# A change to a kernel

A Trainium2 kernel in raw Bass for eight cores. Each change is traced through the code before it is run; then its result is given, and at the end why.

## The inputs

From the reference program:

~~~python
D_MODEL = 1024
BATCH = 1
SEQ = 1024
DEPTH = 1
HEAD_DIM = 64
N_Q_HEADS = 8
N_KV_HEADS = 2
Q_PER_KV = N_Q_HEADS // N_KV_HEADS
ATTN_WIDTH = N_Q_HEADS * HEAD_DIM
KV_WIDTH = N_KV_HEADS * HEAD_DIM
WINDOW = 128
BLOCK = 128
ROPE_THETA = 500000.0
ROT_DIM = HEAD_DIM // 4
POOL_WINDOWS = (2, 4, 8, 16)
N_POOL_GROUPS = len(POOL_WINDOWS)
POOL_WIDTH = D_MODEL - ATTN_WIDTH
POOL_GROUP_WIDTH = POOL_WIDTH // N_POOL_GROUPS
MIX_WIDTH = ATTN_WIDTH + POOL_WIDTH
IN_PROJ_WIDTH = ATTN_WIDTH + 2 * KV_WIDTH + POOL_WIDTH
D_FF = 2816
FFN_RESIDUAL_WEIGHT = 0.5
LN_EPS = 1e-5
DEEPNORM_ALPHA = (2.0 * DEPTH) ** 0.25
DEEPNORM_BETA = (8.0 * DEPTH) ** -0.25
N_SUBLAYERS = 3
ADA_WIDTH = 3 * N_SUBLAYERS * D_MODEL
NEG_INF = -1e30
kernel_name = "hymba_swa_sink_multiscale_pool_macaron_deepnorm_adaln"
_drawn_inputs = setup_inputs
def setup_inputs(seed: int = 0) -> dict:
    key = jax.random.key(seed)
    ks = jax.random.split(key, 24)
    L, D = DEPTH, D_MODEL
    def nrm(k, shape, scale):
        return jax.random.normal(k, shape, jnp.float32) * scale
    v_cols = jnp.ones((IN_PROJ_WIDTH,), jnp.float32).at[
        ATTN_WIDTH + KV_WIDTH:ATTN_WIDTH + 2 * KV_WIDTH].set(DEEPNORM_BETA)
    return {
        "x": nrm(ks[0], (BATCH, SEQ, D), 1.0),
        "c": nrm(ks[1], (BATCH, D), 1.0),
        "w_ada": nrm(ks[2], (L, D, ADA_WIDTH), 0.1 * D ** -0.5),
        "b_ada": nrm(ks[3], (L, ADA_WIDTH), 0.01),
        "ffn1_w1": nrm(ks[4], (L, D, D_FF), D ** -0.5),
        "ffn1_w3": nrm(ks[5], (L, D, D_FF), D ** -0.5),
        "ffn1_w2": nrm(ks[6], (L, D_FF, D), DEEPNORM_BETA * D_FF ** -0.5),
        "ln1_g": 1.0 + nrm(ks[7], (L, D), 0.05),
        "ln1_b": nrm(ks[8], (L, D), 0.05),
        "w_in": nrm(ks[9], (L, D, IN_PROJ_WIDTH), D ** -0.5) * v_cols,
        "b_in": nrm(ks[10], (L, IN_PROJ_WIDTH), 0.01),
        "attn_sinks": nrm(ks[11], (L, N_Q_HEADS), 0.5),
        "w_pool": nrm(ks[12], (L, N_POOL_GROUPS, POOL_GROUP_WIDTH, POOL_GROUP_WIDTH), POOL_GROUP_WIDTH ** -0.5),
        "pool_scale": 1.0 + nrm(ks[13], (L, POOL_WIDTH), 0.1),
        "w_out": nrm(ks[14], (L, MIX_WIDTH, D), DEEPNORM_BETA * MIX_WIDTH ** -0.5),
        "b_out": nrm(ks[15], (L, D), 0.01),
        "ln2_g": 1.0 + nrm(ks[16], (L, D), 0.05),
        "ln2_b": nrm(ks[17], (L, D), 0.05),
        "ffn2_w1": nrm(ks[18], (L, D, D_FF), D ** -0.5),
        "ffn2_w3": nrm(ks[19], (L, D, D_FF), D ** -0.5),
        "ffn2_w2": nrm(ks[20], (L, D_FF, D), DEEPNORM_BETA * D_FF ** -0.5),
        "ln3_g": 1.0 + nrm(ks[21], (L, D), 0.05),
        "ln3_b": nrm(ks[22], (L, D), 0.05),
    }
def setup_inputs(seed=0):
    import zlib
    import numpy as np
    out = dict(_drawn_inputs(seed))
    spreads = {}
    factors = {'b_ada': 8.0, 'b_in': 21.408, 'attn_sinks': 30.059, 'b_out': 7.036}
    for name, (base, spread) in spreads.items():
        noise = np.random.default_rng([zlib.crc32(name.encode()), seed]).standard_normal(out[name].shape)
        drawn = base * np.exp(spread * noise) if base else spread * noise
        out[name] = __import__('jax').numpy.asarray(drawn.astype(out[name].dtype))
    for name, factor in factors.items():
        out[name] = (out[name] * factor).astype(out[name].dtype)
    return out
~~~

## The kernel

This version passes the check below. Parts that the changes do not touch are left out, as marked.

~~~python
import concourse.bass as bass
from concourse import mybir
from contextlib import ExitStack
NCORES = 8
P = 128
D = 1024
S = 1024
KC = D // P
H = 512
FF = 2816
BLOCKS = FF // (2 * P)
HEAD = 64
NH = 8
PER_KV = 4
IN_W = 1280
WIN = (2, 4, 8, 16)
ALPHA = 2.0 ** 0.25
EPS = 1e-5
PREV, OWN = 0, 1
ZA, ZB, ZC = BLOCKS, BLOCKS + 1, BLOCKS + 2
G0 = BLOCKS + 3
PANELS = G0 + BLOCKS
Z_COLS = {ZA: (0, 512), ZB: (512, 512), ZC: (1024, 256)}
Z_K, Z_V, Z_Q = 0, 128, 512
Z_POOL = (256, 384, 1024, 1152)
Z_PREV_W = 768
GATINGS = [(b, tile) for b in range(BLOCKS - 2) for tile in (PREV, OWN)]
GATINGS += [(b, tile) for tile in (PREV, OWN) for b in (BLOCKS - 2, BLOCKS - 1)]
E2 = len(GATINGS)
FIRST = 2
FRONT = 2 * FIRST
BUSY = range(FIRST, BLOCKS - 2)
GROUPS = H // P
EARLY = 4
SH1, SC1, GT1, SH2, SC2, GT2, SH3, SC3, GT3 = range(9)
LAST_W2 = (2 * BLOCKS - 2, 2 * BLOCKS - 1)
LATE = (GT1, SH2, SC2, GT2, SH3, SC3, GT3)
GATES = (GT1, GT2, GT3)
PIECES = EARLY + 2 * len(LATE)
def unit_half(a):
    return LATE[(a - EARLY) // 2], (a - EARLY) % 2
def pieces_of(unit):
    return EARLY + 2 * (LATE.index(unit) + 1)
TAKE = {
    ("A", 2, 0): 4, ("A", 3, 1): 2, ("A", 4, 1): 2, ("A", 4, 2): 4, ("A", 5, 0): 1, ("A", 5, 1): 2, ("A", 5, 2): 2, ("A", 6, 0): 3, ("A", 6, 2): 3,
    ("A", 7, 1): 2, ("A", 8, 0): 3, ("A", 8, 1): 1, ("A", 8, 2): 3, ("T", 0): 5, ("T", 1): 2, ("T", 4): 1, ("B", 0): 2, ("B", 1): 3,
    ("B", 2): 3, ("C", 2, 0): 1, ("C", 2, 1): 1, ("C", 3, 1): 1, ("C", 4, 0): 1, ("C", 9, 0): 2, ("C", 9, 1): 2,
}
PLACES = [("A", b, n) for b in BUSY for n in range(3)] + [("T", n) for n in range(5)] + [("B", n) for n in range(7)]
PLACES += [("C", b, n) for b in range(BLOCKS) for n in range(2)] + [("E", 0)]
def taken(place):
    before = sum(TAKE.get(p, 0) for p in PLACES[:PLACES.index(place)])
    return [(EARLY + n // GROUPS, n % GROUPS) for n in range(before, before + TAKE.get(place, 0))]
def completed(place):
    at = PLACES.index(place)
    return [a for a, g in taken(PLACES[at - 1]) if g == GROUPS - 1] if at > 0 else []
SPREAD_AT = {11: (0, 0), 12: (0, 1)}
LOADS = (
    "d0 w2 d1 w3 a4 d2 w4 w5 d3 a5 w6 d4 a6 a7 d5 a8 a9 d6 w7 w8 d7 w9 a10 d8 w10 a11 d9 a12 "
    "a13 d10 z0 z1 z2 o0 a14 o1 a15 g0 g1 g2 g3 d11 g4 d12 g5 g6 d13 a16 d14 g7 d15 g8 d16 g9 d17 d18 "
    "g10 d19 l0 a17"
)
KINDS = {"a": ("ada", 0), "w": ("w", 0), "z": ("w", ZA), "g": ("w", G0), "d": ("w2", 0), "o": ("wo", 0), "l": ("last", 0)}
def stream():
    order = [("ada", 0), ("ada", 1), ("w", 0), ("ada", 2), ("ada", 3), ("w", 1)]
    for load in LOADS.split():
        kind, base = KINDS[load[0]]
        order.append((kind, base + int(load[1:])))
    return order
RAW, HIGH = 6, 2
ORDER = stream()
STREAM = [what for what in ORDER if what[0] != "w2"]
PLACE = {what: n for n, what in enumerate(STREAM)}
QUARTERED = (PLACE["ada", EARLY - 1],)
def given_back(what):
    kind, x = what
    if kind == "wo":
        return E2 + 5
    if kind == "last":
        return E2 + 6 + BLOCKS
    if kind == "w":
        return GATINGS.index((x, 1)) if x < BLOCKS else E2 + 1 + x - ZA if x < G0 else E2 + 6 + x - G0
    if x < EARLY:
        return -1
    where = next(p for p in PLACES if (x, GROUPS - 1) in taken(p))
    return {"A": 2 * where[1], "T": E2 - 4 + where[1], "B": E2 + 1 + where[1] / 2, "C": E2 + 6 + where[1], "E": PANELS}[where[0]]
def assign():
    slots, holds, before = [], [None] * RAW, []
    for n, what in enumerate(STREAM):
        s = n if n < RAW else min(range(RAW), key=lambda s: (given_back(STREAM[holds[s]]), holds[s]))
        slots.append(s)
        before.append(holds[s])
        holds[s] = n
    return slots, before, min(holds, key=lambda n: given_back(STREAM[n]))
SLOT, BEFORE, LAST_FREE = assign()
USE = [SLOT[:n].count(SLOT[n]) + 1 for n in range(len(STREAM))]
V_BADA, V_G1, V_B1, V_G2, V_B2, V_BOUT, V_PS = 0, 72, 80, 88, 96, 104, 112
NV = 116
T_ID, T_OWN, T_OWN_T, T_PREV_T, T_ROPE, T_FLAG, T_NEG = 0, 128, 256, 384, 512, 576, 577
NT = 578
U1, U2P, U2O, U3 = 0, 8, 12, 16
def above(eng, sem, n):
    if n > 0:
        eng.wait_ge(sem, n)
def layer(nc, t, o_out):
    f32, f32r, u32 = mybir.dt.float32, mybir.dt.float32r, mybir.dt.uint32
    ALU, ACT, AX = mybir.AluOpType, mybir.ActivationFunctionType, mybir.AxisListType
    cur = [(nc.sbuf_base + 31) // 32 * 32]
    def at(name, shape, dtype, offset=None):
        size = 4
        for x in shape[1:]:
            size *= x
        if offset is None:
            offset = cur[0]
            cur[0] += (size + 31) // 32 * 32
        return nc.alloc_sbuf_tensor_at(name, shape, dtype, offset=offset)
    raw_at = cur[0]
    raw = [at(f"raw{s}", [P, KC, H], f32) for s in range(RAW)]
    piece = [at(f"piece{s}", [P, GROUPS, D], f32, raw_at + s * KC * H * 4) for s in range(RAW)]
    low = [at(f"low{s}", [P, KC, H], f32r, raw_at + s * KC * H * 4) for s in range(RAW)]
    last_low = at("last_low", [P, GROUPS, D], f32r, raw_at + SLOT[PLACE["last", 0]] * KC * H * 4)
    high = [at(f"high{s}", [P, KC, H], f32r) for s in range(HIGH)]
    mixed = at("mixed", [P, KC, P], f32, cur[0])
    u_hi = at("u_hi", [P, 2, KC, P], f32r)
    u_lo = at("u_lo", [P, 2, KC, P], f32r)
    h = [at(f"h{i}", [P, D], f32) for i in range(2)]
    tmp = at("tmp", [P, D], f32)
    turned = tmp.rearrange("p (k n) -> p k n", n=P)
    gate = at("gate", [P, D], f32)
    c_row = at("c_row", [P, D], f32)
    c_one = tmp[0:1, :]
    g3_row, b3_row = (piece[SLOT[LAST_FREE]][0:1, i] for i in range(2))
    gated = at("gated", [P, 2, 2 * P], f32)
    gt_hi = [at(f"gt_hi{i}", [P, 2, P], f32r) for i in range(2)]
    gt_lo = [at(f"gt_lo{i}", [P, 2, P], f32r) for i in range(2)]
    tables = at("tables", [P, NT], f32)
    vec = at("vec", [P, NV], f32)
    ones = at("ones", [P, P], f32)
    mods = at("mods", [P, 9 * KC], f32)
    coef = at("coef", [P, 3, 2, KC], f32)
    keep = at("keep", [P, 2, 2, KC], f32)
    sinks = at("sinks", [P, 2 * NH], f32)
    stats = at("stats", [P, 18], f32)
    small = at("small", [P, 8 + 2 * 28 + KC], f32)
    warm = small[:, 5:6]
    mean_var, var_eps, half_pow, rstd = small[:, 0:2], small[:, 2:3], small[:, 3:4], small[:, 4:5]
    row_max, neg_max, sink_sh, sink_exp, row_sum, denom, recip = (
        [small[:, 8 + 28 * kv + 4 * i:12 + 28 * kv + 4 * i] for kv in range(2)] for i in range(7))
    neg_sinks = sinks[:, NH:]
    over = cur[0]
    w2_raw = [at(f"w2_raw{s}", [P, 2, D], f32) for s in range(2)]
    w2_lo = [at(f"w2_lo{s}", [P, 2, D], f32r, over + s * 2 * D * 4) for s in range(2)]
    w2_hi = [at(f"w2_hi{s}", [P, 2, D], f32r) for s in range(2)]
    end = cur[0]
    cur[0] = over
    z_own = at("z_own", [P, IN_W], f32)
    z_prev = at("z_prev", [P, Z_PREV_W], f32)
# ... lines 158 to 165 left out
    own_part = probs.rearrange("p t c n -> p (t c n)")
    cur[0] = max(cur[0], end)
    assert cur[0] <= nc.sbuf_usable_end, (cur[0], nc.sbuf_usable_end)
    ident = tables[:, T_ID:T_ID + P]
    z = (z_prev, z_own)
    ctx = ExitStack()
    with ctx:
        ps = ctx.enter_context(nc.psum_tensor("ps", [P, 8, H], f32))
        def sem(name):
            return ctx.enter_context(nc.semaphore(name))
# ... lines 176 to 179 left out
        high_ok, low_ok = sem("high_ok"), sem("low_ok")
        w2h_ok, w2l_ok = sem("w2h_ok"), sem("w2l_ok")
        ada_sum, mod_ok, coef_ok = sem("ada_sum"), sem("mod_ok"), sem("coef_ok")
        spread_done, gate_ok = sem("spread_done"), sem("gate_ok")
        x_t, u32_ok, uh_ok, u_ready = sem("x_t"), sem("u32_ok"), sem("uh_ok"), sem("u_ready")
        up_done, silu_ok, g_ok, t_done, gh_ok, gl_ok, down_done = (sem(n) for n in (
            "up_done", "silu_ok", "g_ok", "t_done", "gh_ok", "gl_ok", "down_done"))
        part_done, gated_sum, ln_in, ln_stat, ln_mv, ln_var, ln_rstd, n_ok, nt_done = (sem(n) for n in (
            "part_done", "gated_sum", "ln_in", "ln_stat", "ln_mv", "ln_var", "ln_rstd", "n_ok", "nt_done"))
        z_done, z_ok, rope_part, rope_ok, kt_done, kt_ok, qt_done, qt_ok = (sem(n) for n in (
            "z_done", "z_ok", "rope_part", "rope_ok", "kt_done", "kt_ok", "qt_done", "qt_ok"))
        diff_done, diff_ok, pool_done, pooled_ok = (sem(n) for n in ("diff_done", "diff_ok", "pool_done", "pooled_ok"))
        sink_ok, sc_done, prev_ok, sel_ok, max_ok, neg_ok, sd_ok, exp_ok, den_ok, rec_ok, prob_ok = (sem(n) for n in (
            "sink_ok", "sc_done", "prev_ok", "sel_ok", "max_ok", "neg_ok", "sd_ok", "exp_ok", "den_ok", "rec_ok", "prob_ok"))
        pt_done, pt_ok, pv_done, attn_ok, turned_ok = (sem(n) for n in ("pt_done", "pt_ok", "pv_done", "attn_ok", "turned_ok"))
        res_t, res_ok, keep_ok = sem("res_t"), sem("res_ok"), sem("keep_ok")
        rows_done = sem("rows_done")
        last_in, centred, out_ok, stored = sem("last_in"), sem("centred"), sem("out_ok"), sem("stored")
        UP, TR = 4, 6
        def up_bank(e):
            return UP + (e if e < FRONT else e % 2)
        def tr_bank(e):
            return 2 + e if e < 2 else TR + e % 2
        def tick(w, q):
            return 4 * w + q + 1
        halves, parts = (slice(0, H), slice(H, D)), (slice(0, H), slice(H, H + 2 * P), slice(H + 2 * P, D))
        PARTS = [list(zip(cols, banks)) for cols, banks in ((halves, (0, 1)), (halves, (2, 3)), (parts, (4, 5, 1)), (parts, (2, 3, 0)))]
        PARTS_BEFORE = [sum(len(p) for p in PARTS[:l]) for l in range(5)]
        def part_of(cols, bank):
            return ps[:, bank, 0:cols.stop - cols.start]
        NORM_BANKS = ((0, 1), (6, 7), (6, 7), (6, 7))
        RES_BANKS = {1: (6, 7), 2: (0, 1)}
        def w2_raw_of(v):
            return piece[SLOT[PLACE["last", 0]]][:, 2 * LAST_W2.index(v):2 * LAST_W2.index(v) + 2] if v in LAST_W2 else w2_raw[v % 2]
        def w2_lo_of(v):
            return last_low[:, 2 * LAST_W2.index(v):2 * LAST_W2.index(v) + 2] if v in LAST_W2 else w2_lo[v % 2]
        def step(e):
            if e < E2:
                return 0, GATINGS[e][0], GATINGS[e][1], GATINGS[e][0]
            return 1, e - E2, OWN, G0 + e - E2
        def panel_used(w):
            if w < BLOCKS:
                return up_done, GATINGS.index((w, OWN)) + 1
            if w < G0:
                return z_done, {ZA: 3, ZB: 4, ZC: 5}[w]
            return up_done, E2 + w - G0 + 1
        def down_through(e):
            if e < E2 and GATINGS[e][0] == BLOCKS - 1:
                return part_done, PARTS_BEFORE[GATINGS[e][1] + 1]
            return down_done, e + 1 - sum(b == BLOCKS - 1 for b, _ in GATINGS[:e])
        def w2_used(v):
            return down_through(GATINGS.index((v, OWN)) if v < BLOCKS else E2 + v - BLOCKS)
        def used(n):
            kind, x = STREAM[n]
            return {"w": panel_used(x), "wo": (part_done, PARTS_BEFORE[2] + 1 + 2 * x), "ada": (ada_sum, GROUPS * (x + 1))}[kind]
        def landed(eng, n, q):
            if n in QUARTERED:
                eng.wait_ge(raw_in[SLOT[n]][q], 16 * USE[n])
            else:
                eng.wait_ge(raw_in[SLOT[n]][0], 16 * USE[n])
        def width(w):
            return Z_COLS[w][1] if w in Z_COLS else H
        def low_part(eng, w, q0, q1):
            s = SLOT[PLACE["w", w]]
            for q in range(q0, q1):
                eng.wait_ge(high_ok, tick(w, q))
                k, n = slice(2 * q, 2 * q + 2), width(w)
                eng.tensor_tensor(low[s][:, k, 0:n], raw[s][:, k, 0:n], high[w % HIGH][:, k, 0:n].bitcast(f32),
                                  ALU.subtract).then_inc(low_ok, 1)
        block = ctx.enter_context(nc.Block())
        @block.sync
        def _(sp):
            def load(n):
                kind, x = STREAM[n]
                if BEFORE[n] is not None:
                    sp.wait_ge(*used(BEFORE[n]))
                dst = raw[SLOT[n]]
                if kind == "last":
                    for v in LAST_W2:
                        sp.dma_start(w2_raw_of(v), t["down"][1, v - BLOCKS]).then_inc(last_w2_in, 16)
                    return
                if kind == "ada":
                    dst, src = piece[SLOT[n]], t["ada"][x]
                elif kind == "wo":
# ... lines 264 to 271 left out
                if n in QUARTERED:
                    for q in range(GROUPS):
                        rows = src.shape[1] // GROUPS
                        part = slice(q * rows, (q + 1) * rows)
                        sp.dma_start(dst[:, part], src[:, part]).then_inc(raw_in[SLOT[n]][q], 16)
                else:
                    sp.dma_start(dst[:, :, :], src).then_inc(raw_in[SLOT[n]][0], 16)
            def load_w2(v):
                if v == BLOCKS:
                    sp.wait_ge(pv_done, 2)
                elif v >= 2 and v != BLOCKS + 1:
                    sp.wait_ge(*w2_used(v - 2))
                sp.dma_start(w2_raw[v % 2][:, :, :], t["down"][v // BLOCKS, v % BLOCKS]).then_inc(w2_in[v % 2], 16)
# ... lines 285 to 295 left out
            for half, cols in enumerate(halves):
                sp.wait_ge(out_ok, half + 1)
                sp.dma_start(o_out[:, cols], h[1][:, cols]).then_inc(stored, 16)
            sp.wait_ge(stored, 32)
        @block.gpsimd
        def _(pool):
            pool.memset(ones[:, :], 1.0).then_inc(ones_ok, 1)
            pool.memset(half_pow, -0.5).then_inc(ones_ok, 1)
            def rows(dst, name, landed):
                pool.dma_start(dst, t[name].broadcast_to([P, t[name].shape[1]])).then_inc(landed, 16)
            pool.wait_ge(ada_sum, EARLY * GROUPS)
            rows(sinks[:, 0:NH], "sinks", sinks_in)
            def power(l):
                pool.wait_ge(ln_var, l + 1)
                pool.tensor_tensor(rstd, var_eps, half_pow, ALU.pow).then_inc(ln_rstd, 1)
# ... lines 311 to 322 left out
        def _(pe):
            def panel_product(out, w, tile, k0, k1, base=None, per=2, first=False, last=KC - 1):
                hs, ls, n = w % HIGH, SLOT[PLACE["w", w]], width(w)
                for k in range(k0, k1):
                    if k % 2 == 0 and first:
                        pe.wait_ge(low_ok, tick(w, k // 2))
                    if base is not None and k % per == 0:
                        pe.wait_ge(u_ready, base + k // per + 1)
                    x_h, x_l = u_hi[:, tile, k], u_lo[:, tile, k]
                    pe.matmul(out, x_h, high[hs][:, k, 0:n], start=(k == 0), stop=False)
                    pe.matmul(out, x_h, low[ls][:, k, 0:n], start=False, stop=False)
                    mm = pe.matmul(out, x_l, high[hs][:, k, 0:n], start=False, stop=(k == last))
                return mm
            def bank(e):
                return ps[:, up_bank(e)]
            def up(e, k0=0, k1=KC, base=None):
                f, i, tile, w = step(e)
                if k0 == 0:
                    pe.wait_ge(g_ok, e - 3 if e < FRONT + 2 else e - 1)
                mm = panel_product(bank(e), w, tile, k0, k1, base, first=tile == PREV or f == 1)
                if k1 == KC:
                    mm.then_inc(up_done, 1)
                    return mm
            def gated_transposes(e):
                pe.wait_ge(g_ok, e + 1)
                if e >= 2:
                    pe.wait_ge(gl_ok, e - 1)
                if e in SPREAD_AT:
                    pe.wait_ge(gate_ok, 2 * SPREAD_AT[e][0] + SPREAD_AT[e][1] + 1)
                for j in range(2):
                    mm = pe.transpose(ps[:, tr_bank(e), j * P:(j + 1) * P], gated[:, e % 2, j * P:(j + 1) * P], ident)
                mm.then_inc(t_done, 1)
            def down(e):
                f, i, tile, w = step(e)
                v = BLOCKS * f + i
                s, last = v % 2, i == BLOCKS - 1
                pe.wait_ge(gl_ok, e + 1)
                pe.wait_ge(w2l_ok, 2 * v + 2)
                for cols, at_bank in PARTS[tile if f == 0 else 3]:
                    out = part_of(cols, at_bank)
                    for j in range(2):
                        pe.matmul(out, gt_hi[e % 2][:, j], w2_hi[s][:, j, cols], start=(i == 0 and j == 0), stop=False)
                        pe.matmul(out, gt_hi[e % 2][:, j], w2_lo_of(v)[:, j, cols], start=False, stop=False)
                        mm = pe.matmul(out, gt_lo[e % 2][:, j], w2_hi[s][:, j, cols], start=False, stop=(last and j == 1))
                    if last:
                        mm.then_inc(part_done, 1)
                if not last:
                    mm.then_inc(down_done, 1)
            def spread(g, half, out):
                unit = GATES[g]
                pe.wait_ge(mod_ok, 2 * (pieces_of(unit) - 1 + half))
                for c in range(KC // 2):
                    k = unit * KC + KC // 2 * half + c
                    mm = pe.transpose(ps[:, out, c * P:(c + 1) * P], mods[:, k:k + 1].broadcast_to([P, P]), ident)
                mm.then_inc(spread_done, 1)
            def norm_transposes(l, tile):
                for k in range(KC):
                    if k % 4 == 0:
                        pe.wait_ge(n_ok, 2 * l + k // 4 + 1)
                    mm = pe.transpose(ps[:, NORM_BANKS[l][k // 4], k % 4 * P:(k % 4 + 1) * P], h[tile][:, k * P:(k + 1) * P], ident)
                    if k % 4 == 3:
                        mm.then_inc(nt_done, 1)
            def residual_transposes(l):
                for half in range(2):
                    pe.wait_ge(turned_ok, 8 * (l - 1) + 4 * half + 4)
                    for c in range(4):
                        mm = pe.transpose(ps[:, RES_BANKS[l][half], c * P:(c + 1) * P], turned[:, 4 * half + c], ident)
                    mm.then_inc(res_t, 1)
            def stay_busy(out, n):
                for _ in range(n):
                    pe.matmul(ps[:, out], ident, tables[:, 0:H], start=True, stop=True)
            pe.wait_ge(ones_ok, 2)
            pe.wait_ge(c_in, 16)
# ... lines 396 to 443 left out
            def project(w, tile, out, k0=0, k1=KC, base=None):
                mm = panel_product(ps[:, out, 0:width(w)], w, tile, k0, k1, base, first=tile == PREV or w in (ZB, ZC))
                if k1 == KC:
                    mm.then_inc(z_done, 1)
# ... lines 448 to 455 left out
            norm_transposes(1, OWN)
            project(ZA, PREV, 4, 6, KC, U2P)
            project(ZA, OWN, 0, base=U2O)
            project(ZB, OWN, 1, 0, 4)
            pe.wait_ge(rope_ok, 2)
            for tile in range(2):
                mm = pe.transpose(ps[:, 2, tile * P:(tile + 1) * P], z[tile][:, Z_K:Z_K + P], ident)
            mm.then_inc(kt_done, 1)
            project(ZB, OWN, 1, 4, KC)
            pe.wait_ge(z_ok, 1)
            project(ZC, OWN, 4)
            pe.wait_ge(kt_ok, 1)
            stay_busy(2, 2)
            pe.wait_ge(rope_ok, 3)
            for c in range(PER_KV):
                mm = pe.transpose(ps[:, 3, c * P:(c + 1) * P], z_own[:, Z_Q + c * P:Z_Q + (c + 1) * P], ident)
            mm.then_inc(qt_done, 1)
            def out_product(part, ks, first, last):
                cols, out = part[0], part_of(*part)
                j = cols.start // H
                n = PLACE["wo", j]
                landed(pe, n, 0)
                for k in ks:
                    mm = pe.matmul(out, mixed[:, k], raw[SLOT[n]][:, k, cols.start - j * H:cols.stop - j * H],
                                   start=(first and k == ks[0]), stop=(last and k == ks[-1]))
                return mm
            def scores(kv):
                rows = slice(kv * HEAD, (kv + 1) * HEAD)
                above(pe, sel_ok, kv)
                for c in range(PER_KV):
                    mm = pe.matmul(ps[:, c // 2, c % 2 * 2 * P:(c % 2 + 1) * 2 * P], q_t[rows, c],
                                   k_t[rows].rearrange("p t n -> p (t n)"), start=True, stop=True)
                mm.then_inc(sc_done, 1)
            def prob_transposes(kv):
                pe.wait_ge(prob_ok, kv + 1)
                for c in range(PER_KV):
                    mm = pe.transpose(ps[:, TR + kv, c * P:(c + 1) * P], probs[:, kv, c], ident)
                mm.then_inc(pt_done, 1)
            def values(kv):
                rows = slice(kv * HEAD, (kv + 1) * HEAD)
                pe.wait_ge(pt_ok, 2 * kv + 2)
                for tile in (OWN, PREV):
                    v = z[tile][:, Z_V + kv * HEAD:Z_V + (kv + 1) * HEAD]
                    mm = pe.matmul(ps[rows, 2], v, pt[:, tile].rearrange("p c n -> p (c n)"), start=(tile == OWN), stop=(tile == PREV))
                mm.then_inc(pv_done, 1)
            def pool_group(tile, g):
                c0 = Z_POOL[g] - (IN_W - Z_PREV_W if tile == PREV and g >= 2 else 0)
                return z[tile][:, c0:c0 + P]
            pe.wait_ge(qt_ok, 1)
# ... lines 505 to 509 left out
                for tile in range(2):
                    mm = pe.matmul(ps[:, 2, g * P:(g + 1) * P], pool_group(tile, g), window[:, tile, g],
                                   start=(tile == 0), stop=(tile == 1))
            mm.then_inc(diff_done, 1)
            scores(1)
            pe.wait_ge(diff_ok, 1)
            for g in range(4):
                mm = pe.matmul(ps[:, 3, g * P:(g + 1) * P], w_pool[:, g], diff_t[:, g], start=True, stop=True)
            mm.then_inc(pool_done, 1)
            pe.wait_ge(res_ok, 2)
            prob_transposes(0)
            pe.wait_ge(pooled_ok, 4)
            out_product(PARTS[2][0], (4, 5, 6, 7), True, False)
            values(0)
            prob_transposes(1)
            spread(1, 0, 3)
            pe.wait_ge(sel_ok, 2)
            spread(1, 1, 0)
            values(1)
            for part in PARTS[2][1:]:
                out_product(part, (4, 5, 6, 7), True, False)
            pe.wait_ge(attn_ok, 2)
            for part in PARTS[2]:
                out_product(part, (0, 1, 2, 3), False, True).then_inc(part_done, 1)
            stay_busy(2, 2)
            norm_transposes(2, OWN)
            stay_busy(2, 1)
            for e in range(E2, E2 + BLOCKS):
                i = e - E2
                up(e, 0, 4, U3 if i == 0 else None)
                if i > 0:
                    gated_transposes(e - 1)
                up(e, 4, KC, U3 if i == 0 else None)
                if i == 0:
                    residual_transposes(2)
                else:
                    pe.wait_ge(res_ok, 4)
                    down(e - 1)
# ... lines 548 to 551 left out
            pe.wait_ge(last_in, 32)
            pe.wait_ge(gate_ok, 6)
            for row, first_bank in ((g3_row, UP), (b3_row, TR)):
                for half, cols in enumerate(halves):
                    mm = pe.matmul(ps[:, first_bank + half], ones[0:1, :], row[:, cols], start=True, stop=True)
                mm.then_inc(rows_done, 1)
        @block.scalar
        def _(act):
            def high_part(w, q0, q1):
                n, width_w = PLACE["w", w], width(w)
                if w >= HIGH and q0 == 0:
                    act.wait_ge(*panel_used(w - HIGH))
                for q in range(q0, q1):
                    landed(act, n, q)
                    k = slice(2 * q, 2 * q + 2)
                    act.activation(high[w % HIGH][:, k, 0:width_w], raw[SLOT[n]][:, k, 0:width_w], ACT.Copy).then_inc(high_ok, 1)
            def w2_high(v, j):
                if j == 0:
                    if v in LAST_W2:
                        act.wait_ge(last_w2_in, 32)
                    else:
                        act.wait_ge(w2_in[v % 2], 16 * (v // 2 + 1))
                    if v >= 2:
                        act.wait_ge(*w2_used(v - 2))
                act.activation(w2_hi[v % 2][:, j], w2_raw_of(v)[:, j], ACT.Copy).then_inc(w2h_ok, 1)
            def silu(e):
                act.wait_ge(up_done, e + 1)
                if e >= 2:
                    act.wait_ge(t_done, e - 1)
                act.activation(gated[:, e % 2], ps[:, up_bank(e), 0:2 * P], ACT.Silu).then_inc(silu_ok, 1)
            def gated_high(e):
                act.wait_ge(t_done, e + 1)
                if e >= 2:
                    act.wait_ge(*down_through(e - 2))
                src = ps[:, tr_bank(e), 0:2 * P].rearrange("p (j n) -> p j n", j=2)
                act.activation(gt_hi[e % 2][:, :, :], src, ACT.Copy).then_inc(gh_ok, 1)
            def modulate(l):
                sub = 1 + l // 2
                act.wait_ge(coef_ok, 3 * sub)
                if l == 1:
                    act.wait_ge(z_done, 1)
                for k in range(KC):
                    if k % 4 == 0:
                        act.wait_ge(nt_done, 2 * l + k // 4 + 1)
                    act.activation(tmp[:, k * P:(k + 1) * P], ps[:, NORM_BANKS[l][k // 4], k % 4 * P:(k % 4 + 1) * P], ACT.Identity,
                                   bias=coef[:, sub, 1, k:k + 1], scale=coef[:, sub, 0, k:k + 1]).then_inc(u32_ok, 1)
            def residual(l):
                act.wait_ge(keep_ok, 5)
                act.wait_ge(u_ready, (U2O, U3)[l - 1] + KC // 2)
                for k in range(KC):
                    act.activation(turned[:, k], ps[:, NORM_BANKS[l][k // 4], k % 4 * P:(k % 4 + 1) * P], ACT.Identity,
                                   bias=keep[:, l - 1, 1, k:k + 1], scale=keep[:, l - 1, 0, k:k + 1]).then_inc(turned_ok, 1)
            def residual_store(l):
                for half in range(2):
                    act.wait_ge(res_t, 2 * (l - 1) + half + 1)
                    act.activation(h[0][:, half * H:(half + 1) * H], ps[:, RES_BANKS[l][half]], ACT.Copy).then_inc(res_ok, 1)
            def gate_store(g, half, bank):
                act.wait_ge(spread_done, 2 * g + half + 1)
                if g > 0:
                    act.wait_ge(gated_sum, PARTS_BEFORE[g + 1])
                act.activation(gate[:, half * H:(half + 1) * H], ps[:, bank], ACT.Copy,
                               scale=1.0 if GATES[g] == GT2 else 0.5).then_inc(gate_ok, 1)
            def spread_gate(e):
                if e in SPREAD_AT:
                    gate_store(*SPREAD_AT[e], TR + e % 2)
            def load_table(func):
                act.wait_ge(ones_ok, 2)
                act.activation(warm, ones[:, 0:1], func).then_inc(warm_ok, 1)
# ... lines 620 to 682 left out
            act.wait_ge(kt_done, 1)
            act.activation(k_t[:, :, :], ps[:, 2, 0:2 * P].rearrange("p (t n) -> p t n", t=2), ACT.Copy).then_inc(kt_ok, 1)
            act.wait_ge(qt_done, 1)
            act.activation(q_t[:, :, :], ps[:, 3].rearrange("p (c n) -> p c n", c=PER_KV), ACT.Copy).then_inc(qt_ok, 1)
            def pooled():
                act.wait_ge(pool_done, 1)
                for g in range(4):
                    act.activation(mixed[:, 4 + g], ps[:, 3, g * P:(g + 1) * P], ACT.Copy, scale=vec[:, V_PS + g:V_PS + g + 1]).then_inc(pooled_ok, 1)
            def prev_scores(kv):
                act.wait_ge(sc_done, kv + 1)
                src = ps[:, 0:2].rearrange("p b (c k) -> p (b c) k", c=2)[:, :, 0:P]
                act.activation(probs[:, kv], src, ACT.Identity, bias=tables[:, T_NEG:T_NEG + 1],
                               scale=tables[:, T_FLAG:T_FLAG + 1]).then_inc(prev_ok, 1)
            def exps(kv):
                act.wait_ge(neg_ok, kv + 1)
                for c in range(PER_KV):
                    act.activation(probs[:, kv, c], probs[:, kv, c], ACT.Exp, bias=neg_max[kv][:, c:c + 1], scale=HEAD ** -0.5,
                                   accum_out=row_sum[kv][:, c:c + 1]).then_inc(exp_ok, 1)
                act.wait_ge(sd_ok, kv + 1)
                act.activation(sink_exp[kv], sink_sh[kv], ACT.Exp).then_inc(exp_ok, 1)
            def attended(kv):
                rows = slice(kv * HEAD, (kv + 1) * HEAD)
                act.wait_ge(pv_done, kv + 1)
                act.activation(mixed[rows, 0:PER_KV], ps[rows, 2].rearrange("p (c n) -> p c n", c=PER_KV), ACT.Copy).then_inc(attn_ok, 1)
            prev_scores(0)
            residual_store(1)
            act.wait_ge(diff_done, 1)
            act.activation(diff_t[:, :, :], ps[:, 2].rearrange("p (g n) -> p g n", g=4), ACT.Copy).then_inc(diff_ok, 1)
            exps(0)
            prev_scores(1)
# ... lines 713 to 715 left out
            attended(0)
            gate_store(1, 0, 3)
            gate_store(1, 1, 0)
            high_part(G0, 0, 1)
            attended(1)
            high_part(G0, 1, 4)
            high_part(G0 + 1, 0, 4)
            modulate(2)
            residual(2)
            for e in range(E2, E2 + BLOCKS):
                i = e - E2
                silu(e)
                for j in range(2):
                    w2_high(BLOCKS + i, j)
                if i + 2 < BLOCKS:
                    high_part(G0 + i + 2, 0, 2)
                if i == 0:
                    residual_store(2)
                gated_high(e)
                if i + 2 < BLOCKS:
                    high_part(G0 + i + 2, 2, 4)
            for half in range(2):
                gate_store(2, half, (1, UP + 1)[half])
        @block.vector
        def _(dve):
            def w2_low(v, j0, j1):
                for j in range(j0, j1):
                    dve.wait_ge(w2h_ok, 2 * v + j + 1)
                    dve.tensor_tensor(w2_lo_of(v)[:, j], w2_raw_of(v)[:, j], w2_hi[v % 2][:, j].bitcast(f32), ALU.subtract).then_inc(w2l_ok, 1)
            def gate_product(e):
                dve.wait_ge(silu_ok, e + 1)
                dve.tensor_tensor(gated[:, e % 2], gated[:, e % 2], ps[:, up_bank(e), 2 * P:4 * P], ALU.mult).then_inc(g_ok, 1)
            def gated_low(e):
                dve.wait_ge(gh_ok, e + 1)
                src = ps[:, tr_bank(e), 0:2 * P].rearrange("p (j n) -> p j n", j=2)
                dve.tensor_tensor(gt_lo[e % 2][:, :, :], src, gt_hi[e % 2][:, :, :].bitcast(f32), ALU.subtract).then_inc(gl_ok, 1)
            def ada(a, g0=0, g1=GROUPS):
                n = PLACE["ada", a]
                for g in range(g0, g1):
                    if a < EARLY:
                        out = coef[:, 0, g // 2, 2 * a + g % 2:2 * a + g % 2 + 1]
                    else:
                        k = unit_half(a)[0] * KC + GROUPS * unit_half(a)[1] + g
                        out = mods[:, k:k + 1]
                    landed(dve, n, g)
                    row = piece[SLOT[n]][:, g]
                    dve.scalar_tensor_tensor(row, row, 1.0, c_row[:, :], ALU.mult, ALU.mult, accum_out=out).then_inc(ada_sum, 1)
            def ada_store(a):
                dve.wait_ge(ada_sum, GROUPS * (a + 1))
                if a < EARLY:
                    for x, (unit, plus) in enumerate(((SC1, 1.0), (SH1, 0.0))):
# ... lines 767 to 775 left out
            def coefs(s):
                a, b = coef[:, s, 0], coef[:, s, 1]
                sh, sc = (mods[:, u * KC:(u + 1) * KC] for u in ((SH2, SC2), (SH3, SC3))[s - 1])
                g, beta = (vec[:, v:v + KC] for v in ((V_G1, V_B1), (V_G2, V_B2))[s - 1])
                dve.wait_ge(mod_ok, 2 * pieces_of((SC2, SC3)[s - 1]))
                dve.scalar_tensor_tensor(a, sc, 1.0, g, ALU.add, ALU.mult).then_inc(coef_ok, 1)
                dve.scalar_tensor_tensor(b, sc, 1.0, beta, ALU.add, ALU.mult).then_inc(coef_ok, 1)
                dve.wait_ge(coef_ok, 3 * s - 1)
                dve.tensor_tensor(b, b, sh, ALU.add).then_inc(coef_ok, 1)
            def keep_coefs(l):
                g, beta = (vec[:, v:v + KC] for v in ((V_G1, V_B1), (V_G2, V_B2))[l - 1])
                dve.tensor_scalar(keep[:, l - 1, 0], g, ALPHA, None, ALU.mult).then_inc(keep_ok, 1)
                if l == 2:
                    dve.tensor_scalar(keep[:, 1, 1], beta, ALPHA, None, ALU.mult).then_inc(keep_ok, 1)
                    return
                bias = small[:, 64:64 + KC]
                dve.wait_ge(mod_ok, 2 * pieces_of(GT2))
                dve.tensor_tensor(bias, mods[:, GT2 * KC:(GT2 + 1) * KC], vec[:, V_BOUT:V_BOUT + KC], ALU.mult).then_inc(keep_ok, 1)
                dve.wait_ge(keep_ok, 4)
                dve.scalar_tensor_tensor(keep[:, 0, 1], beta, ALPHA, bias, ALU.mult, ALU.add).then_inc(keep_ok, 1)
            def first_input(k):
                u = tmp[:, k % 4 * 2 * P:(k % 4 + 1) * 2 * P].rearrange("p (t n) -> p t n", t=2)
                dve.wait_ge(u32_ok, k + 1)
                dve.wait_ge(uh_ok, k + 1)
                dve.tensor_tensor(u_lo[:, :, k], u, u_hi[:, :, k].bitcast(f32), ALU.subtract).then_inc(u_ready, 1)
            def input_parts(l, tile):
                for pair in range(KC // 2):
                    u = tmp[:, 2 * pair * P:(2 * pair + 2) * P].rearrange("p (k n) -> p k n", k=2)
                    x_h, x_l = u_hi[:, tile, 2 * pair:2 * pair + 2], u_lo[:, tile, 2 * pair:2 * pair + 2]
                    dve.wait_ge(u32_ok, KC * (l + 1) + 2 * pair + 2)
                    dve.tensor_copy(x_h, u).then_inc(uh_ok, 1)
                    dve.wait_ge(uh_ok, KC + KC // 2 * l + pair + 1)
                    dve.tensor_tensor(x_l, u, x_h.bitcast(f32), ALU.subtract).then_inc(u_ready, 1)
            def norm_stats(l):
                x, scratch = h[0] if l == 0 else h[1], own_part if l == 1 else tmp
                dve.wait_ge(gate_ok, (2, 2, 4, 6)[l])
                dve.wait_ge(u_ready, (U2P, U2O, U3, U3 + KC // 2)[l])
                before = PARTS_BEFORE[l]
                for i, (cols, bank) in enumerate(PARTS[l]):
                    dve.wait_ge(part_done, before + i + 1)
                    dve.tensor_tensor(scratch[:, cols], part_of(cols, bank), gate[:, cols], ALU.mult).then_inc(gated_sum, 1)
                    dve.wait_ge(gated_sum, before + i + 1)
                    if l >= 2:
                        dve.wait_ge(res_ok, 2 * (l - 2) + cols.start // H + 1)
                        dve.tensor_tensor(x[:, cols], scratch[:, cols], h[0][:, cols], ALU.add).then_inc(ln_in, 1)
                    else:
                        dve.scalar_tensor_tensor(x[:, cols], x[:, cols], ALPHA, scratch[:, cols], ALU.mult, ALU.add).then_inc(ln_in, 1)
                    dve.wait_ge(ln_in, before + i + 1)
                    dve.bn_stats(stats[:, 6 * i:6 * i + 6], x[:, cols]).then_inc(ln_stat, 1)
                dve.wait_ge(ln_stat, PARTS_BEFORE[l + 1])
                dve.bn_aggr(mean_var, stats[:, 0:6 * len(PARTS[l])]).then_inc(ln_mv, 1)
                dve.wait_ge(ln_mv, l + 1)
                dve.tensor_scalar(var_eps, mean_var[:, 1:2], EPS, None, ALU.add).then_inc(ln_var, 1)
            def normalise(l):
                x = h[0] if l == 0 else h[1]
                dve.wait_ge(ln_rstd, l + 1)
                for cols in halves:
                    dve.tensor_scalar(x[:, cols], x[:, cols], mean_var[:, 0:1], rstd, ALU.subtract, ALU.mult).then_inc(n_ok, 1)
            dve.wait_ge(c_ok, 1)
            ada(0)
# ... lines 836 to 866 left out
            def more(*place):
                for a in completed(place):
                    ada_store(a)
                for a, g in taken(place):
                    ada(a, g, g + 1)
# ... lines 872 to 915 left out
            def z_store(n):
                w, tile = ((ZA, PREV), (ZA, OWN), (ZB, OWN), (ZC, PREV), (ZC, OWN))[n]
                c0, cn = Z_COLS[w]
                dve.wait_ge(z_done, (2, 3, 4, 1, 5)[n])
                if n == 0:
                    dve.wait_ge(mix_in, 48)
                to = Z_PREV_W - cn if (w, tile) == (ZC, PREV) else c0
                dve.tensor_tensor(z[tile][:, to:to + cn], ps[:, z_bank[n], 0:cn], b_in[:, c0:c0 + cn], ALU.add).then_inc(z_ok, 1)
# ... lines 924 to 949 left out
            def probabilities(kv):
                dve.wait_ge(exp_ok, 5 * (kv + 1))
                dve.tensor_tensor(denom[kv], row_sum[kv], sink_exp[kv], ALU.add).then_inc(den_ok, 1)
                dve.wait_ge(den_ok, kv + 1)
                dve.reciprocal(recip[kv], denom[kv]).then_inc(rec_ok, 1)
                dve.wait_ge(rec_ok, kv + 1)
                dve.tensor_tensor(probs[:, kv], probs[:, kv], recip[kv].unsqueeze(2).broadcast_to([P, PER_KV, P]), ALU.mult).then_inc(prob_ok, 1)
            def masked(kv):
                dve.wait_ge(pt_done, kv + 1)
                above(dve, pv_done, kv)
                for tile, m in ((OWN, T_OWN_T), (PREV, T_PREV_T)):
                    dve.tensor_tensor(pt[:, tile], ps[:, TR + kv].rearrange("p (c n) -> p c n", c=PER_KV),
                                      tables[:, m:m + P].unsqueeze(1).broadcast_to([P, PER_KV, P]), ALU.mult).then_inc(pt_ok, 1)
# ... lines 963 to 987 left out
            coefs(2)
            low_part(dve, G0, 0, 4)
            more("B", 5)
            norm_stats(2)
            normalise(2)
            low_part(dve, G0 + 1, 0, 1)
            input_parts(2, OWN)
            low_part(dve, G0 + 1, 1, 4)
            more("B", 6)
            for e in range(E2, E2 + BLOCKS):
                i = e - E2
                gate_product(e)
                w2_low(BLOCKS + i, 0, 2)
                if i + 2 < BLOCKS:
                    low_part(dve, G0 + i + 2, 0, 2)
                more("C", i, 0)
                gated_low(e)
                if i + 2 < BLOCKS:
                    low_part(dve, G0 + i + 2, 2, 4)
                more("C", i, 1)
            more("E", 0)
            norm_stats(3)
            for half, cols in enumerate(halves):
                x = h[1][:, cols]
                if half == 0:
                    dve.wait_ge(rows_done, 1)
                dve.scalar_tensor_tensor(x, x, mean_var[:, 0:1], ps[:, UP + half], ALU.subtract, ALU.mult).then_inc(centred, 1)
                if half == 0:
                    dve.wait_ge(ln_rstd, 4)
                    dve.wait_ge(rows_done, 2)
                dve.wait_ge(centred, half + 1)
                dve.scalar_tensor_tensor(x, x, rstd, ps[:, TR + half], ALU.mult, ALU.add).then_inc(out_ok, 1)
def _tables(core):
# ... lines 1021 to 1027 left out
    tables[:, T_FLAG] = core > 0
    tables[:, T_NEG] = 0.0 if core else -1e30
    rot = HEAD // 4
    freq = (500000.0 ** (-np.arange(0, rot, 2, dtype=np.float64) / rot)).astype(np.float32)
# ... lines 1032 to 1041 left out
def _chunks(a):
    return a.reshape(a.shape[0] // P, P, a.shape[1]).swapaxes(0, 1)
def kernel(**inputs):
# ... lines 1045 to 1054 left out
    def columns(*names):
        return [_chunks(v[n].reshape(-1, 1))[:, :, 0] for n in names]
    ada = v["w_ada"].T.reshape(9, KC, P, D)
# ... lines 1058 to 1061 left out
        w1, w3 = (v[f + n].reshape(D, BLOCKS, 2 * P) for n in ("_w1", "_w3"))
# ... lines 1063 to 1078 left out
    for core in range(NCORES):
# ... lines 1080 to 1083 left out
    t = {name: nc.dram_tensor(name, a.shape, mybir.dt.from_np(a.dtype), kind="ExternalInput").ap() for name, a in in_maps[0].items()}
    out = nc.dram_tensor("out", (P, D), mybir.dt.float32, kind="ExternalOutput").ap()
# ... lines 1086 to 1089 left out
~~~

## The check

Each version is built for the chip and then run in the instruction-level simulator with its race detector on. The run must end, and the outputs must be finite and agree with the reference within bounds. A version can fail by a data race, a semaphore race, a deadlock, NaN or inf, wrong values, a read of memory that it has not written, or a refusal by the build. The simulator fills memory that was never written with NaN and refuses most reads of bytes that still belong to an earlier tile.

## Change 1, to the kernel above

~~~diff
--- before.py
+++ after.py
@@ -42,9 +42,9 @@
 def pieces_of(unit):
     return EARLY + 2 * (LATE.index(unit) + 1)
 TAKE = {
-    ("A", 2, 0): 4, ("A", 3, 1): 2, ("A", 4, 1): 2, ("A", 4, 2): 4, ("A", 5, 0): 1, ("A", 5, 1): 2, ("A", 5, 2): 2, ("A", 6, 0): 3, ("A", 6, 2): 3,
-    ("A", 7, 1): 2, ("A", 8, 0): 3, ("A", 8, 1): 1, ("A", 8, 2): 3, ("T", 0): 5, ("T", 1): 2, ("T", 4): 1, ("B", 0): 2, ("B", 1): 3,
-    ("B", 2): 3, ("C", 2, 0): 1, ("C", 2, 1): 1, ("C", 3, 1): 1, ("C", 4, 0): 1, ("C", 9, 0): 2, ("C", 9, 1): 2,
+    ("A", 2, 0): 2, ("A", 2, 2): 2, ("A", 3, 0): 1, ("A", 3, 1): 1, ("A", 3, 2): 1, ("A", 4, 0): 4, ("A", 4, 1): 1, ("A", 5, 0): 2, ("A", 5, 1): 4,
+    ("A", 5, 2): 1, ("A", 6, 1): 1, ("A", 6, 2): 2, ("A", 7, 2): 3, ("A", 8, 0): 2, ("A", 8, 1): 2, ("A", 8, 2): 3, ("T", 0): 4, ("T", 1): 3,
+    ("T", 3): 1, ("T", 4): 4, ("B", 1): 3, ("B", 2): 1, ("C", 2, 1): 2, ("C", 5, 1): 1, ("C", 8, 0): 1, ("C", 9, 1): 2, ("C", 10, 0): 2,
 }
 PLACES = [("A", b, n) for b in BUSY for n in range(3)] + [("T", n) for n in range(5)] + [("B", n) for n in range(7)]
 PLACES += [("C", b, n) for b in range(BLOCKS) for n in range(2)] + [("E", 0)]
@@ -56,8 +56,8 @@
     return [a for a, g in taken(PLACES[at - 1]) if g == GROUPS - 1] if at > 0 else []
 SPREAD_AT = {11: (0, 0), 12: (0, 1)}
 LOADS = (
-    "d0 w2 d1 w3 a4 d2 w4 w5 d3 a5 w6 d4 a6 a7 d5 a8 a9 d6 w7 w8 d7 w9 a10 d8 w10 a11 d9 a12 "
-    "a13 d10 z0 z1 z2 o0 a14 o1 a15 g0 g1 g2 g3 d11 g4 d12 g5 g6 d13 a16 d14 g7 d15 g8 d16 g9 d17 d18 "
+    "a4 d0 d1 w2 w3 d2 w4 w5 d3 a5 d4 a6 w6 d5 a7 a8 a9 d6 w7 w8 d7 w9 a10 d8 a11 w10 d9 a12 "
+    "a13 d10 z0 z1 a14 o0 z2 g0 a15 o1 g1 g2 g3 d11 g4 g5 d12 g6 d13 a16 d14 g7 d15 g8 d16 d17 g9 d18 "
     "g10 d19 l0 a17"
 )
 KINDS = {"a": ("ada", 0), "w": ("w", 0), "z": ("w", ZA), "g": ("w", G0), "d": ("w2", 0), "o": ("wo", 0), "l": ("last", 0)}
@@ -119,7 +119,9 @@
     piece = [at(f"piece{s}", [P, GROUPS, D], f32, raw_at + s * KC * H * 4) for s in range(RAW)]
     low = [at(f"low{s}", [P, KC, H], f32r, raw_at + s * KC * H * 4) for s in range(RAW)]
     last_low = at("last_low", [P, GROUPS, D], f32r, raw_at + SLOT[PLACE["last", 0]] * KC * H * 4)
+    high_at = cur[0]
     high = [at(f"high{s}", [P, KC, H], f32r) for s in range(HIGH)]
+    last_high = at("last_high", [P, GROUPS, D], f32r, high_at + (PANELS - 2) % HIGH * KC * H * 4)
     mixed = at("mixed", [P, KC, P], f32, cur[0])
     u_hi = at("u_hi", [P, 2, KC, P], f32r)
     u_lo = at("u_lo", [P, 2, KC, P], f32r)
@@ -140,7 +142,7 @@
     coef = at("coef", [P, 3, 2, KC], f32)
     keep = at("keep", [P, 2, 2, KC], f32)
     sinks = at("sinks", [P, 2 * NH], f32)
-    stats = at("stats", [P, 18], f32)
+    stats = at("stats", [P, 24], f32)
     small = at("small", [P, 8 + 2 * 28 + KC], f32)
     warm = small[:, 5:6]
     mean_var, var_eps, half_pow, rstd = small[:, 0:2], small[:, 2:3], small[:, 3:4], small[:, 4:5]
@@ -202,8 +204,9 @@
             return 2 + e if e < 2 else TR + e % 2
         def tick(w, q):
             return 4 * w + q + 1
-        halves, parts = (slice(0, H), slice(H, D)), (slice(0, H), slice(H, H + 2 * P), slice(H + 2 * P, D))
-        PARTS = [list(zip(cols, banks)) for cols, banks in ((halves, (0, 1)), (halves, (2, 3)), (parts, (4, 5, 1)), (parts, (2, 3, 0)))]
+        halves, quarters = [[slice(n * D // m, (n + 1) * D // m) for n in range(m)] for m in (2, 4)]
+        parts = (*quarters[:2], halves[1])
+        PARTS = [list(zip(cols, banks)) for cols, banks in ((halves, (0, 1)), (halves, (2, 3)), (quarters, (4, 5, 1, 0)), (parts, (2, 3, 0)))]
         PARTS_BEFORE = [sum(len(p) for p in PARTS[:l]) for l in range(5)]
         def part_of(cols, bank):
             return ps[:, bank, 0:cols.stop - cols.start]
@@ -211,6 +214,8 @@
         RES_BANKS = {1: (6, 7), 2: (0, 1)}
         def w2_raw_of(v):
             return piece[SLOT[PLACE["last", 0]]][:, 2 * LAST_W2.index(v):2 * LAST_W2.index(v) + 2] if v in LAST_W2 else w2_raw[v % 2]
+        def w2_hi_of(v):
+            return last_high[:, 2 * LAST_W2.index(v):2 * LAST_W2.index(v) + 2] if v in LAST_W2 else w2_hi[v % 2]
         def w2_lo_of(v):
             return last_low[:, 2 * LAST_W2.index(v):2 * LAST_W2.index(v) + 2] if v in LAST_W2 else w2_lo[v % 2]
         def step(e):
@@ -231,7 +236,7 @@
             return down_through(GATINGS.index((v, OWN)) if v < BLOCKS else E2 + v - BLOCKS)
         def used(n):
             kind, x = STREAM[n]
-            return {"w": panel_used(x), "wo": (part_done, PARTS_BEFORE[2] + 1 + 2 * x), "ada": (ada_sum, GROUPS * (x + 1))}[kind]
+            return {"w": panel_used(x), "wo": (part_done, PARTS_BEFORE[2] + 2 + 2 * x), "ada": (ada_sum, GROUPS * (x + 1))}[kind]
         def landed(eng, n, q):
             if n in QUARTERED:
                 eng.wait_ge(raw_in[SLOT[n]][q], 16 * USE[n])
@@ -361,9 +366,9 @@
                 for cols, at_bank in PARTS[tile if f == 0 else 3]:
                     out = part_of(cols, at_bank)
                     for j in range(2):
-                        pe.matmul(out, gt_hi[e % 2][:, j], w2_hi[s][:, j, cols], start=(i == 0 and j == 0), stop=False)
+                        pe.matmul(out, gt_hi[e % 2][:, j], w2_hi_of(v)[:, j, cols], start=(i == 0 and j == 0), stop=False)
                         pe.matmul(out, gt_hi[e % 2][:, j], w2_lo_of(v)[:, j, cols], start=False, stop=False)
-                        mm = pe.matmul(out, gt_lo[e % 2][:, j], w2_hi[s][:, j, cols], start=False, stop=(last and j == 1))
+                        mm = pe.matmul(out, gt_lo[e % 2][:, j], w2_hi_of(v)[:, j, cols], start=False, stop=(last and j == 1))
                     if last:
                         mm.then_inc(part_done, 1)
                 if not last:
@@ -465,7 +470,6 @@
             pe.wait_ge(z_ok, 1)
             project(ZC, OWN, 4)
             pe.wait_ge(kt_ok, 1)
-            stay_busy(2, 2)
             pe.wait_ge(rope_ok, 3)
             for c in range(PER_KV):
                 mm = pe.transpose(ps[:, 3, c * P:(c + 1) * P], z_own[:, Z_Q + c * P:Z_Q + (c + 1) * P], ident)
@@ -519,14 +523,16 @@
             pe.wait_ge(res_ok, 2)
             prob_transposes(0)
             pe.wait_ge(pooled_ok, 4)
-            out_product(PARTS[2][0], (4, 5, 6, 7), True, False)
+            for part in PARTS[2][:2]:
+                out_product(part, (4, 5, 6, 7), True, False)
             values(0)
             prob_transposes(1)
             spread(1, 0, 3)
             pe.wait_ge(sel_ok, 2)
             spread(1, 1, 0)
             values(1)
-            for part in PARTS[2][1:]:
+            pe.wait_ge(gate_ok, 4)
+            for part in PARTS[2][2:]:
                 out_product(part, (4, 5, 6, 7), True, False)
             pe.wait_ge(attn_ok, 2)
             for part in PARTS[2]:
@@ -571,9 +577,11 @@
                         act.wait_ge(last_w2_in, 32)
                     else:
                         act.wait_ge(w2_in[v % 2], 16 * (v // 2 + 1))
-                    if v >= 2:
+                    if v in LAST_W2:
+                        act.wait_ge(*panel_used(PANELS - 2))
+                    elif v >= 2:
                         act.wait_ge(*w2_used(v - 2))
-                act.activation(w2_hi[v % 2][:, j], w2_raw_of(v)[:, j], ACT.Copy).then_inc(w2h_ok, 1)
+                act.activation(w2_hi_of(v)[:, j], w2_raw_of(v)[:, j], ACT.Copy).then_inc(w2h_ok, 1)
             def silu(e):
                 act.wait_ge(up_done, e + 1)
                 if e >= 2:
@@ -725,8 +733,9 @@
             for e in range(E2, E2 + BLOCKS):
                 i = e - E2
                 silu(e)
-                for j in range(2):
-                    w2_high(BLOCKS + i, j)
+                if i + 1 < BLOCKS:
+                    for j in range(2):
+                        w2_high(BLOCKS + i, j)
                 if i + 2 < BLOCKS:
                     high_part(G0 + i + 2, 0, 2)
                 if i == 0:
@@ -734,6 +743,9 @@
                 gated_high(e)
                 if i + 2 < BLOCKS:
                     high_part(G0 + i + 2, 2, 4)
+                elif i + 2 == BLOCKS:
+                    for j in range(2):
+                        w2_high(BLOCKS + i + 1, j)
             for half in range(2):
                 gate_store(2, half, (1, UP + 1)[half])
         @block.vector
@@ -741,7 +753,7 @@
             def w2_low(v, j0, j1):
                 for j in range(j0, j1):
                     dve.wait_ge(w2h_ok, 2 * v + j + 1)
-                    dve.tensor_tensor(w2_lo_of(v)[:, j], w2_raw_of(v)[:, j], w2_hi[v % 2][:, j].bitcast(f32), ALU.subtract).then_inc(w2l_ok, 1)
+                    dve.tensor_tensor(w2_lo_of(v)[:, j], w2_raw_of(v)[:, j], w2_hi_of(v)[:, j].bitcast(f32), ALU.subtract).then_inc(w2l_ok, 1)
             def gate_product(e):
                 dve.wait_ge(silu_ok, e + 1)
                 dve.tensor_tensor(gated[:, e % 2], gated[:, e % 2], ps[:, up_bank(e), 2 * P:4 * P], ALU.mult).then_inc(g_ok, 1)
@@ -997,13 +1009,16 @@
             for e in range(E2, E2 + BLOCKS):
                 i = e - E2
                 gate_product(e)
-                w2_low(BLOCKS + i, 0, 2)
+                if i + 1 < BLOCKS:
+                    w2_low(BLOCKS + i, 0, 2)
                 if i + 2 < BLOCKS:
                     low_part(dve, G0 + i + 2, 0, 2)
                 more("C", i, 0)
                 gated_low(e)
                 if i + 2 < BLOCKS:
                     low_part(dve, G0 + i + 2, 2, 4)
+                elif i + 2 == BLOCKS:
+                    w2_low(BLOCKS + i + 1, 0, 2)
                 more("C", i, 1)
             more("E", 0)
             norm_stats(3)
~~~

### Trace

1. The hunks in order.
 - `TAKE`: new spread of ada rows over places. `LOADS`: new load order, so new `SLOT`, `BEFORE`, `USE`, `LAST_FREE`.
 - `high_at`, `last_high`: a second name for `high[1]`. `stats` grows from 18 to 24 columns.
 - `halves`, `quarters`, `parts`, `PARTS[2]` (now four parts, banks 4,5,1,0), `PARTS[3]` (256, 256, 512 on banks 2,3,0).
 - `w2_hi_of`; `used("wo")` gets +2; `down` and `w2_low` read through `w2_hi_of`.
 - One `stay_busy(2, 2)` goes. Two output parts are issued early, and `gate_ok >= 4` comes before the last two.
 - `w2_high` of 20 and 21 waits `panel_used(23)`. Panel 21's split moves from i=10 to i=9 on ACT and DVE.

2. Space. `stats` was 72 bytes padded to 96, and 24*4 = 96. `last_high` takes an explicit offset, so `cur` does not move. (25-2)%2 = 1, and `[P,4,1024]` f32r is 16384 bytes, exactly `high[1]`. Growth is zero.

3. `TAKE` sum: running totals are A2 4, A3 7, A4 12, A5 19, A6 22, A7 25, A8 32, T0 36, T1 39, T3 40, T4 44, B1 47, B2 48, C2 50, C5 51, C8 52, C9 54, C10 56. The need is 14*4 = 56. Pieces end at: a4 A22, a5 A40, a6 A41, a7 A51, a8 A61, a9 A72, a10 A81, a11 A82, a12 T0, a13 T3, a14 T4, a15 B2, a16 C8,0, a17 C10,0.

4. Are pieces stored before their readers? The spreads at e=11,12 need `mod_ok` 10 and 12; a5 is stored at A41, in block 4. GT2 (a11) ends at A82 and SC3 (a15) at B2, both as before. SC2's a9 moves from A71 to A72, stored at A80; the call of `coefs(1)` is left out. a17 moves from C9,1 to C10,0, so its store moves to C10,1, after `gated_low(E2+10)`. `more("C", 10, 1)` is called, so the store does happen.

5. Can that late store close a cycle? `spread(2,1)` waits `mod_ok` 36. DVE reaches the store after `gated_low(32)`, which needs `gh_ok` 33, then `t_done` 33 from `gated_transposes(32)`. The PE lines after the loop are left out. With the transposes ahead of the spread and of `down(32)` there is no cycle; `spread(2,1)` ahead of the last transposes would hang. The printed lines do not settle this; it stays a residual risk.

6. Slots by hand. Start: a0,a1,w0,a2,a3,w1 in 0 to 5. Then a4 over a0, w2/a1, w3/a2, w4/a3, w5/w0, a5/w1, a6/a4, w6/w2, a7/w3, a8/a5, a9/a6, w7/w4, w8/a7, w9/w5, a10/a8, a11/w6, w10/a9, a12/w7, a13/a10, z0/a11, z1/w8, a14/a12, o0/w9, z2/w10, g0/a13, a15/a14, o1/z0, g1/z1, g2/a15, g3/z2, g4/o0, g5/o1, g6/g0, a16/g1, g7/g2, g8/g3, g9/g4, g10/g5, l0/g6, a17/g7. `LAST_FREE` is g8 (36, first in `holds` on the tie with a16), which `used` handles.

7. Does SP, in order, block a load whose consumer it waits for? First trips: d2 waits `down_done` 2 with w2, w3 and a4 queued ahead, as before. d4 waits `down_done` 6 with w5 ahead but no longer w6. `high_part(6)` waits `up_done` 10, and up(9) lies behind transposes that need `gl_ok` past 5, so down(5) cannot need w6. d5 has a6 and w6 ahead; d6 has a7, a8, a9.
 Middle: w8 waits `ada_sum` 32 (A51) with w7 already queued. a10 waits A61 and w10 waits A72; A72 touches a9 and one row of a10, both queued. a13 waits A81, whose a11 row is queued.

8. Around the mixer: a14 waits T0, z2 waits `up_done` 22, g0 waits T3, a15 waits T4 (a14 queued). o1 waits `z_done` 3, behind a15, which B1 needs. g2 waits B2, g3 `z_done` 5, d11 `pv_done` 2. `values(1)` needs only o0 beforehand, and o1 is queued too. g4 waits part 6, g5 part 8, then d12, first needed at i=1. No cycle.

9. Last phase: d13 waits down(22), at PE i=1, which needs d11 only. d16 waits down(25), at i=4; d15 and g6 are queued. d17 waits down(26), at i=5; d16 and g7 are queued. g9 follows and ACT needs it at i=7. d19 waits down(28), i=7, with g9 and d18 queued. l0 waits `up_done` 29 and a17 `up_done` 30; rows of a17 start at C9,1. All close.

10. Part counts: `PARTS_BEFORE` is 0,2,4,8,11. `used("wo", x)` gives 6 and 8: quarters 0 and 1 read wo0, quarters 2 and 3 read wo1, and the final round runs in that order. `gate_store(2)` waits `gated_sum` 8, the four sums of `norm_stats(2)`. `res_ok` waits are 1,1,2,2 for l=2 and 3,3,4 for l=3. `bn_aggr` reads 24 and 18 columns, all written.

11. Bank 5 is now written before `values(0)`. Its FFN1 reader `gate_product` is long past. If a z product with pool columns used it, its `z_store` must precede the pool matmuls that read them; `z_bank` and that wait are left out, but `diff_done`, `diff_ok`, `pool_done`, `pooled_ok` lie between.

12. Bank 0 receives quarter 3 after `spread(1, 1, 0)`, which `gate_store(1, 1, 0)` reads on ACT. Would PE overwrite or collide? `pe.wait_ge(gate_ok, 4)` closes it: counts are 2 from gate 0 and 2 from gate 1. Is it circular? ACT needs `spread_done` 4 and `gated_sum` 4, with `attended(0)` ahead (`pv_done` 1); PE has issued `spread_done` 4 and `pv_done` 1, and DVE supplies `gated_sum` 4 in `norm_stats(1)`. `attended(1)` follows the gate stores and needs `pv_done` 2, already issued. Bank 1 is behind `sel_ok` 2.

13. Bank 0 later: `residual_transposes(2)` rewrites banks 0 and 1. It waits `turned_ok`, ACT waited `u_ready` U3+4, and DVE does that after all of `norm_stats(2)`. down(22) writes bank 0 after `res_ok` 4. Each part of `PARTS[2]` and of `PARTS[3]` has a bank to itself, so no `start` of one clears another; the Trainium skill's PSUM page gives that clearing as the whole bank.

14. `last_high`: at i=9 ACT waits `up_done` 32, the end of up(31), the last reader of `high[1]`. DVE's reads of it lie behind `low_ok`, which PE waited for. Panel 24 lives in `high[0]`. `w2h_ok` order stays 20 then 21, and i=10 does neither again. ACT's `gated_high(31)` ahead of `w2_high(21)` needs transposes(31), within up(32), whose low parts DVE made at i=8. down(31) waits `w2l_ok` 42 and down(32) 44, both supplied at i=9.

15. The removed `stay_busy(2, 2)` wrote only bank 2 scratch; `kt_ok` and `rope_ok` waits stay. Operand dtypes are unchanged: f32r highs, bitcast to f32 for DVE.

16. Weighing: nothing printed fails. The riskiest new access is quarter 3 into bank 0, closed by `pe.wait_ge(gate_ok, 4)`; next is `last_high` over `high[1]`, closed by `panel_used(PANELS - 2)`. The remaining doubt is the unseen place of the last spread (step 5), a hang if it precedes the last transposes. The forecast is a pass.

Verdict before the run: it passes the check (chance of passing: 87 in 100).

### Result

The version passed the check. It also gave the right result on a Trainium2 chip.

## Why change 1 passed

A near version failed with a data race:

~~~text
PsumBankConflict: PSUM bank conflict (core 0): PE WRITE(ps) and the earlier Activation READ(ps) both use PSUM bank 0, partitions 0-31, and nothing orders them: the earlier instruction is Activation instruction #192 and engine PE is only synchronized with Activation instructions through #188.
Prior Instruction I-2625 : ACT Activation wait:S[gated_sum]>=4 out=[dt.float32@gate_77_set+512:[[1024, 128], [1, 512]]] in=[dt.float32@ps_set:[[4096, 128], [1, 512]], 0, 1, 0] func=ActivationFunctionType.Copy  update:S[gate_ok]++1
[cut]
~~~

From that version to this one:

~~~diff
--- before.py
+++ after.py
@@ -43,7 +43,7 @@
     return EARLY + 2 * (LATE.index(unit) + 1)
 TAKE = {
-    ("A", 2, 0): 4, ("A", 3, 1): 2, ("A", 4, 1): 2, ("A", 4, 2): 4, ("A", 5, 0): 1, ("A", 5, 1): 2, ("A", 5, 2): 2, ("A", 6, 0): 3, ("A", 6, 2): 3,
-    ("A", 7, 1): 2, ("A", 8, 0): 3, ("A", 8, 1): 1, ("A", 8, 2): 3, ("T", 0): 5, ("T", 1): 2, ("T", 4): 1, ("B", 0): 2, ("B", 1): 3,
-    ("B", 2): 3, ("C", 2, 0): 1, ("C", 2, 1): 1, ("C", 3, 1): 1, ("C", 4, 0): 1, ("C", 9, 0): 2, ("C", 9, 1): 2,
+    ("A", 2, 0): 2, ("A", 2, 2): 2, ("A", 3, 0): 1, ("A", 3, 1): 1, ("A", 3, 2): 1, ("A", 4, 0): 4, ("A", 4, 1): 1, ("A", 5, 0): 2, ("A", 5, 1): 4,
+    ("A", 5, 2): 1, ("A", 6, 1): 1, ("A", 6, 2): 2, ("A", 7, 2): 3, ("A", 8, 0): 2, ("A", 8, 1): 2, ("A", 8, 2): 3, ("T", 0): 4, ("T", 1): 3,
+    ("T", 3): 1, ("T", 4): 4, ("B", 1): 3, ("B", 2): 1, ("C", 2, 1): 2, ("C", 5, 1): 1, ("C", 8, 0): 1, ("C", 9, 1): 2, ("C", 10, 0): 2,
 }
 PLACES = [("A", b, n) for b in BUSY for n in range(3)] + [("T", n) for n in range(5)] + [("B", n) for n in range(7)]
@@ -57,6 +57,6 @@
 SPREAD_AT = {11: (0, 0), 12: (0, 1)}
 LOADS = (
-    "d0 w2 d1 w3 a4 d2 w4 w5 d3 a5 w6 d4 a6 a7 d5 a8 a9 d6 w7 w8 d7 w9 a10 d8 w10 a11 d9 a12 "
-    "a13 d10 z0 z1 z2 o0 a14 o1 a15 g0 g1 g2 g3 d11 g4 d12 g5 g6 d13 a16 d14 g7 d15 g8 d16 g9 d17 d18 "
+    "a4 d0 d1 w2 w3 d2 w4 w5 d3 a5 d4 a6 w6 d5 a7 a8 a9 d6 w7 w8 d7 w9 a10 d8 a11 w10 d9 a12 "
+    "a13 d10 z0 z1 a14 o0 z2 g0 a15 o1 g1 g2 g3 d11 g4 g5 d12 g6 d13 a16 d14 g7 d15 g8 d16 d17 g9 d18 "
     "g10 d19 l0 a17"
 )
@@ -532,4 +532,5 @@
             spread(1, 1, 0)
             values(1)
+            pe.wait_ge(gate_ok, 4)
             for part in PARTS[2][2:]:
                 out_product(part, (4, 5, 6, 7), True, False)
~~~

The easiest place to break is PSUM bank 0. `spread(1, 1, 0)` puts the second half of the gate there. `gate_store(1, 1, 0)` reads it on ACT, and `PARTS[2]` now sends its fourth quarter to the same bank (`(4, 5, 1, 0)`).

`pe.wait_ge(gate_ok, 4)` keeps it right. Gate 0 gives two counts, `gate_store(1, 0, 3)` the third and `gate_store(1, 1, 0)` the fourth, each attached to the ACT read itself. The wait closes no cycle, because the stores need `spread_done` 4, `gated_sum` 4 and `pv_done` 1, all issued or supplied before PE waits.

The near version lacks this line; it also has the old `TAKE` and `LOADS`, which do not order PE against this ACT read. Its message names the ACT read that waits `gated_sum>=4`, writes `gate` at +512 and updates `gate_ok`, which is `gate_store(1, 1, 0)`. The PE instruction is cut; in program order the first PE write to bank 0 after `spread(1, 1, 0)` is the first product of the fourth quarter. `pe.wait_ge(attn_ok, 2)` would order PE behind that store, but it stands after this product.

The kernel before the change used `(parts, (4, 5, 1))`, so no part of the output projection (`PARTS[2]`) touched bank 0. The deciding rule is the checker's in the message: accesses to one bank and quadrant (here bank 0, partitions 0-31) by two engines must be ordered. The PSUM skill page gives the same rule per bank and quadrant.

The trace in hindsight. The forecast was right. Step 12 decided it: it asked whether PE could overwrite or collide in bank 0, counted `gate_ok` to 4 and ruled out a cycle; the near version's message confirms that hazard. Recounted: `TAKE` sums to 56, `PARTS_BEFORE` is 0, 2, 4, 8, 11, `panel_used(23)` is `up_done` 32, and the slot chain and `LAST_FREE` = g8 hold. Step 4 left the call of `coefs(1)` open, step 5 the place of the last spread, step 11 `z_bank` and its wait. The pass shows that none of them hangs or races in the simulator; the chip's right result shows that it ran to the end there.

To carry over. When an accumulation part is moved into a PSUM bank that another engine still evacuates, find that engine's last read and check that the writer waits for that read's own increment, or for one that orders it behind that read, before its first write, not at a later wait.
